# A change to a kernel

A Trainium2 kernel in raw Bass. Each change is traced through the code before it is run; then its result is given, and at the end why.

## The inputs

From the reference program:

~~~python
D_MODEL = 2048
BATCH = 1
SEQ = 256
DEPTH = 1
CHUNK = 64
HEAD_DIM = 64
N_Q_HEADS = 16
N_KV_HEADS = 4
Q_PER_KV = N_Q_HEADS // N_KV_HEADS
ATTN_WINDOW = 128
WIN_CHUNKS = ATTN_WINDOW // CHUNK
ATTN_WIDTH = N_Q_HEADS * HEAD_DIM
KV_WIDTH = N_KV_HEADS * HEAD_DIM
SGU_BLOCK = 128
SGU_GROUPS = 8
SGU_GROUP_DIM = 128
SGU_WIDTH = SGU_GROUPS * SGU_GROUP_DIM
SGU_OFFSET = ATTN_WIDTH + 2 * KV_WIDTH
IN_WIDTH = SGU_OFFSET + 2 * SGU_WIDTH
N_BRANCHES = 2
N_GROUPS = 4
EXPERTS_PER_GROUP = 8
N_EXPERTS = N_GROUPS * EXPERTS_PER_GROUP
TOP_K_IN_GROUP = 2
EXPERT_FF = 256
NORM_EPS = 1e-6
NEG_INF = -1e30
kernel_name = "hybrid_swa_sink_sgu_hmoe_block"
_drawn_inputs = setup_inputs
def setup_inputs(seed: int = 0) -> dict:
    key = jax.random.key(seed)
    ks = jax.random.split(key, 24)
    f32 = jnp.float32
    L, D = DEPTH, D_MODEL
    def nrm(k, shape, scale):
        return jax.random.normal(k, shape, f32) * scale
    return {
        "x": nrm(ks[0], (BATCH, SEQ, D), 1.0),
        "norm_mix_g": 1.0 + nrm(ks[1], (L, D), 0.02),
        "w_in": nrm(ks[2], (L, D, IN_WIDTH), D ** -0.5),
        "b_in": nrm(ks[3], (L, IN_WIDTH), 0.01),
        "attn_sinks": nrm(ks[4], (L, N_Q_HEADS), 0.5),
        "norm_v_g": 1.0 + nrm(ks[5], (L, SGU_WIDTH), 0.02),
        "w_spatial": nrm(ks[6], (L, SGU_GROUPS, SGU_BLOCK, SGU_BLOCK), SGU_BLOCK ** -0.5),
        "b_spatial": 1.0 + nrm(ks[7], (L, SGU_GROUPS, SGU_BLOCK), 0.1),
        "w_gate": nrm(ks[8], (L, D, N_BRANCHES * D), D ** -0.5),
        "b_gate": nrm(ks[9], (L, N_BRANCHES * D), 0.01),
        "w_branch_a": nrm(ks[10], (L, ATTN_WIDTH, D), ATTN_WIDTH ** -0.5),
        "w_branch_b": nrm(ks[11], (L, SGU_WIDTH, D), SGU_WIDTH ** -0.5),
        "w_out": nrm(ks[12], (L, D, D), D ** -0.5),
        "norm_ffn_g": 1.0 + nrm(ks[13], (L, D), 0.02),
        "w_router_group": nrm(ks[14], (L, D, N_GROUPS), D ** -0.5),
        "b_router_group": nrm(ks[15], (L, N_GROUPS), 0.01),
        "w_router_expert": nrm(ks[16], (L, D, N_EXPERTS), D ** -0.5),
        "b_router_expert": nrm(ks[17], (L, N_EXPERTS), 0.01),
        "w_e_gate": nrm(ks[18], (L, N_EXPERTS, D, EXPERT_FF), D ** -0.5),
        "w_e_up": nrm(ks[19], (L, N_EXPERTS, D, EXPERT_FF), D ** -0.5),
        "w_e_down": nrm(ks[20], (L, N_EXPERTS, EXPERT_FF, D), EXPERT_FF ** -0.5),
        "norm_final_g": 1.0 + nrm(ks[21], (D,), 0.02),
    }
def setup_inputs(seed=0):
    import zlib
    import numpy as np
    out = dict(_drawn_inputs(seed))
    spreads = {}
    factors = {'attn_sinks': 8.0,
     'b_gate': 7.261,
     'b_router_group': 43.125,
     'norm_final_g': 7.633,
     'b_in': 3.54,
     'norm_v_g': 3.661,
     'b_router_expert': 3.764}
    for name, (base, spread) in spreads.items():
        noise = np.random.default_rng([zlib.crc32(name.encode()), seed]).standard_normal(out[name].shape)
        drawn = base * np.exp(spread * noise) if base else spread * noise
        out[name] = __import__('jax').numpy.asarray(drawn.astype(out[name].dtype))
    for name, factor in factors.items():
        out[name] = (out[name] * factor).astype(out[name].dtype)
    return out
~~~

## The kernel

This version passes the check below. Parts that the changes do not touch are left out, as marked.

~~~python
from contextlib import ExitStack
import concourse.bass as bass
from concourse import mybir
F32 = mybir.dt.float32
F32R = mybir.dt.float32r
I32 = mybir.dt.int32
U32 = mybir.dt.uint32
ALU = mybir.AluOpType
ACT = mybir.ActivationFunctionType
AX_X = mybir.AxisListType.X
P = 128
KB = 1024
CHUNK, HEAD, Q_PER_KV = 64, 64, 4
COLS = 512
PIECE = 2048
ROUND = 4
EPS = 1e-6
DENSE_RAW, DENSE_PARTS = 4, 2
EXP_RAW, EXP_PARTS = 6, 3
LOWEST = -3.0e38
class Chain:
    def __init__(self, eng, sem, base=0):
        self.eng, self.sem, self.base, self.n = eng, sem, base, 0
# ... lines 24 to 31 left out
def build_trunk(nc, a, out):
    T, D = a["x"].shape[1], a["x"].shape[2]
    TT, KT = T // P, D // P
# ... lines 35 to 43 left out
    NG = a["w_router_group"].shape[2]
# ... lines 45 to 49 left out
    NC = D // COLS
    C_ROUND0 = A1 + A2
    D_ROUND0 = C_ROUND0 + 3 * NC
    DENSE = ROUND * (D_ROUND0 + NC)
# ... lines 54 to 56 left out
    with ExitStack() as ctx:
# ... lines 58 to 60 left out
        def at(name, kb, shape, dt=F32):
            nbytes = 4
            for n in shape[1:]:
                nbytes *= n
            assert kb * KB + nbytes <= room, name
            return nc.alloc_sbuf_tensor_at(name, shape, dt, offset=base + int(kb * KB))
        def sem(name):
            return ctx.enter_context(nc.semaphore(name))
        bank = [ctx.enter_context(nc.psum_tensor(f"bank{i}", [P, COLS], F32)) for i in range(8)]
        resid = at("resid", 0, [P, TT, D])
# ... lines 71 to 75 left out
        whi = at("whi", 16, [P, EXP_PARTS, PIECE], F32R)
        wlo = at("wlo", 40, [P, EXP_PARTS, PIECE], F32R)
        actT_hi = at("actT_hi", 64, [P, KT, T], F32R)
        actT_lo = at("actT_lo", 80, [P, KT, T], F32R)
        x2_hi = actT_hi[:].rearrange("p k t -> p (k t)").rearrange("p (t d) -> p t d", t=TT)
        x2_lo = actT_lo[:].rearrange("p k t -> p (k t)").rearrange("p (t d) -> p t d", t=TT)
# ... lines 82 to 86 left out
        y_out = at("y_out", 96, [P, TT, D])
        xraw = at("xraw", 128, [P, EXP_RAW, PIECE])
        x0 = at("x0", 128, [P, TT, D])
        xs0 = at("xs0", 144, [P, 4 * TT, KT // 4, P])
        g_rows = at("g_rows", 160, [2 * KT, P])
        sq0 = at("sq0", 168, [P, D])
        proj = at("proj", 128, [P, TT, IN_W])
        merged = at("merged", 128, [P, TT, D])
        sga = at("sga", 144, [P, TT, COLS])
        sgb = at("sgb", 148, [P, TT, COLS])
        gyb = at("gyb", 152, [P, TT, COLS])
# ... lines 98 to 102 left out
        s_act = at("s_act", 176, [P, FF])
        hid = at("hid", 177, [P, FF])
        hT_hi = at("hT_hi", 178, [P, 2, P], F32R)
# ... lines 106 to 112 stand in the diff
        sq_h = at("sq_h", 186, [P, COLS])
        bias_a = at("bias_a", 188, [P, COLS])
        bias_b = at("bias_b", 190, [P, COLS])
        ident = at("ident", 192, [P, P])
        ident_r = at("ident_r", 192.5, [P, P], F32R)
        before = at("before", 193, [P, P])
# ... lines 119 to 124 left out
        gbig = at("gbig", 196.875, [P, D])
# ... lines 126 to 134 left out
        ssq = small("ssq", [P, 4 * TT])
        ms = small("ms", [P, 4 * TT])
        rstd = small("rstd", [P, 4 * TT])
        gT = small("gT", [P, 2 * KT])
        credit = small("credit", [P, 16])
# ... lines 140 to 151 left out
        def rsmall(name, shape, dt=F32):
            t = small(name, shape, dt)
            assert small_at[0] <= 192, name
            return t
        small_at[0] = 188.25
# ... lines 157 to 162 stand in the diff
        gif = rsmall("gif", [P, TT, 8])
        ngm = rsmall("ngm", [P, TT])
        gexp = rsmall("gexp", [P, TT, NG])
        gsum = rsmall("gsum", [P, TT])
        gval = rsmall("gval", [P, TT])
        goh = rsmall("goh", [P, TT, NG])
        own = rsmall("own", [P, TT, NG, EPG])
        inl = rsmall("inl", [P, TT, EPG])
        em8 = rsmall("em8", [P, TT, 8])
        ei8 = rsmall("ei8", [P, TT, 8], U32)
        eif = rsmall("eif", [P, TT, 8])
        ed = rsmall("ed", [P, TT])
        ee = rsmall("ee", [P, TT])
        es1 = rsmall("es1", [P, TT])
        ew0 = rsmall("ew0", [P, TT])
        ew1 = rsmall("ew1", [P, TT])
        ca = rsmall("ca", [P, TT, EPG + 2])
        cb = rsmall("cb", [P, TT, EPG])
# ... lines 181 to 197 left out
        xraw_in = [sem(f"xraw_in{s}") for s in range(EXP_RAW)]
        bias_a_in, bias_b_in = sem("bias_a_in"), sem("bias_b_in")
        resid_in, g2_in, wr_in, br_in, gf_in = (sem(n) for n in ("resid_in", "g2_in", "wr_in", "br_in", "gf_in"))
        out_done = sem("out_done")
        hi_made, lo_made, piece_used = sem("hi_made"), sem("lo_made"), sem("piece_used")
        consts, ident_r_made, small_made = sem("consts"), sem("ident_r_made"), sem("small_made")
        ssq_made, mean_made, ms_made, rstd_made = (sem(n) for n in ("ssq_made", "mean_made", "ms_made", "rstd_made"))
# ... lines 205 to 222 left out
        x2_hi_made, x2_lo_made, lg_full = sem("x2_hi_made"), sem("x2_lo_made"), sem("lg_full")
# ... lines 224 to 226 left out
        cw_full = sem("cw_full")
        xg_full, xg_hi_made, xg_lo_made = sem("xg_full"), sem("xg_hi_made"), sem("xg_lo_made")
        silu_made, hid_made = sem("silu_made"), sem("hid_made")
# ... lines 230 to 236 stand in the diff
        def await_used(eng, n):
            eng.wait_ge(piece_used, n + (DENSE_PARTS + 1))
        def await_chunk(eng, t, full, n, last_piece):
            if t == 0:
                eng.wait_ge(full, n + 1)
            else:
                await_used(eng, last_piece)
# ... lines 244 to 248 left out
        out_v = out.rearrange("b (t p) d -> p (b t) d", p=P)
        def chunked(w):
            return w[0].rearrange("(k p) (c n) -> p k c n", p=P, n=COLS)
        w_in_v, w_gate_v, w_out_v = chunked(a["w_in"]), chunked(a["w_gate"]), chunked(a["w_out"])
        w_a_v, w_b_v = chunked(a["w_branch_a"]), chunked(a["w_branch_b"])
        b_in_v = a["b_in"].rearrange("a (c n) -> a c n", n=COLS)
# ... lines 255 to 261 left out
        def _(sp):
            def load_piece(r, k, view, kt, c):
                sp.wait_ge(lo_made, ROUND * r + k + 1)
# ... lines 265 to 267 left out
            def load_round(r, views):
                for k, (view, kt, c) in enumerate(views):
                    load_piece(r, k, view, kt, c)
            def full(view, c):
                return [(view, 4 * k, c) for k in range(4)]
# ... lines 273 to 278 left out
            for t in range(TT):
                for h in range(2):
                    cols = slice(h * D // 2, (h + 1) * D // 2)
                    sp.dma_start(x0[:, t, cols], x_v[:, t, cols]).then_inc(x_in[2 * t + h], 16)
# ... lines 283 to 303 left out
            for t in range(TT):
                sp.dma_start(resid[:, t, :], x_v[:, t, :]).then_inc(resid_in, 16)
            sp.wait_ge(yaT_lo_made, NKV)
            sp.dma_start(gbig[:], wide(a["norm_ffn_g"])).then_inc(g2_in, 16)
# ... lines 308 to 311 left out
            def load_expert(i, e, m, kind, k):
                s, use = m % EXP_RAW, PER_G // EXP_RAW * i + m // EXP_RAW
                if kind == "gu":
                    for h, view in enumerate((wg_v, wu_v)):
                        sp.dma_start(xraw[:, s, h * KB:(h + 1) * KB].rearrange("p (k f) -> p k f", f=FF),
                                     view[e, :, 4 * k:4 * k + 4, :]).then_inc(xraw_in[s], 16)
                else:
                    for h in range(2):
                        sp.dma_start(xraw[:, s, h * KB:(h + 1) * KB],
# ... lines 321 to 335 stand in the diff
                        load_expert(0, 1, m, "gu", m - 4)
            sp.wait_ge(hg_made, TT * NC)
            sp.dma_start(gbig[:], wide(a["norm_final_g"].rearrange("(a n) -> a n", a=1))).then_inc(gf_in, 16)
# ... lines 339 to 345 left out
            def load_at(i, e, j, q, kind, k):
                s = (4 + q) % EXP_RAW
                if kind == "gu":
                    for h, view in enumerate((wg_v, wu_v)):
                        sp.dma_start(xraw[:, s, h * KB:(h + 1) * KB].rearrange("p (k f) -> p k f", f=FF),
                                     view[e, :, 4 * k:4 * k + 4, :]).then_inc(xraw_in[s], 16)
                else:
                    for h in range(2):
                        sp.dma_start(xraw[:, s, h * KB:(h + 1) * KB],
                                     wd_v[e, :, k, h * KB:(h + 1) * KB]).then_inc(xraw_in[s], 16)
# ... lines 356 to 372 left out
            sp.wait_ge(ctl_made, 1)
            more = sp.value_load(ctl[0:1, 0:1], min_val=0, max_val=1)
# ... lines 375 to 384 stand in the diff
            pool.memset(ident[:], 0.0).then_inc(pool_order, 1)
            pool.memset(before[:], 1.0).then_inc(pool_order, 1)
# ... lines 387 to 396 left out
            pool.memset(credit[:, 15:16], 0.0).then_inc(consts, 1)
            def permuted(tile, chunk):
                return tile.rearrange("t (k p) -> t k p", p=P)[:, :, bass.ds(chunk * (COLS // KT), COLS // KT)]
            pool.wait_ge(g2_in, 16)
            with pool.Fori(0, NC) as n:
                for t in range(TT):
                    pool.wait_ge(acc_free, 2 * (A1 + A2 + NC) + 2 + 2 * n + t + 1)
                    cols = bass.ds(n * COLS, COLS)
# ... lines 405 to 413 stand in the diff
                act.wait_ge(arrived, 32 * use + 32)
                return act.activation(whi[:, slot, :], src, ACT.Copy)
            def dense_hi(r, k):
                act.wait_ge(piece_used, ROUND * r + k + 1)
                make_hi(k % DENSE_PARTS, raw_in[k], r, raw[:, k, :]).then_inc(hi_made, 1)
            def sum_squares(n, src, junk):
                act.activation(junk, src, ACT.Square, accum_out=ssq[:, n:n + 1]).then_inc(ssq_made, 1)
            def root(n):
                act.wait_ge(ms_made, n + 1)
                act.activation(rstd[:, n:n + 1], ms[:, n:n + 1], ACT.Sqrt).then_inc(rstd_made, 1)
            for u in range(8):
# ... lines 425 to 427 left out
                t, k4 = divmod(u, 4)
                act.activation(actT_hi[:, 4 * k4:4 * k4 + 4, t * P:(t + 1) * P], xs0[:, u, :, :],
                               ACT.Copy).then_inc(xT_hi_made, 1)
            act.activation(ident_r[:], ident[:], ACT.Copy).then_inc(ident_r_made, 1)
            dense_hi(0, 1)
            for t in range(TT):
                if t:
                    act.wait_ge(ssq_made, t)
# ... lines 436 to 443 left out
            def evac_heads(g):
# ... lines 445 to 453 left out
                act.activation(yaT_hi[:, bass.ds(2 * g, 2), :], yat[:], ACT.Copy).then_inc(yaT_hi_made, 1)
            def attention_a(g, r, first):
# ... lines 456 to 461 left out
                act.activation(qkv[:, :, 0:4 * HEAD], proj[:, :, bass.ds(4 * HEAD * g, 4 * HEAD)],
                               ACT.Copy).then_inc(qkv_made, 1)
                act.activation(qkv[:, :, 4 * HEAD:5 * HEAD], proj[:, :, bass.ds(HEAD * g + K_OFF, HEAD)],
                               ACT.Copy).then_inc(qkv_made, 1)
                act.activation(qkv[:, :, 5 * HEAD:6 * HEAD], proj[:, :, bass.ds(HEAD * g + V_OFF, HEAD)],
                               ACT.Copy).then_inc(qkv_made, 1)
                act.wait_ge(qkT_full, 3 * g + 3)
                for t in range(TT):
                    act.activation(qT[:, 2 * t:2 * t + 2, :, :].rearrange("p c h q -> p h c q"),
                                   bank[2 + t][0:HEAD, :].rearrange("p (h c q) -> p h c q", h=4, c=2),
                                   ACT.Copy).then_inc(qkT_made, 1)
                act.activation(kT[:], bank[4][0:HEAD, 0:T], ACT.Copy).then_inc(qkT_made, 1)
                dense_hi(r, 2)
                dense_hi(r, 3)
                for b in range(2):
                    act.wait_ge(max_made, 2 * g + b + 1)
                    for tile in range(4):
                        w = CHUNK if b == 0 and tile < 2 else P
                        act.activation(prob[b][:, tile, 0:w], bank[5 + b][:, tile * P:tile * P + w], ACT.Exp,
                                       bias=nmx[:, b, tile:tile + 1], scale=SCALE,
                                       accum_out=rsum[:, b, tile:tile + 1]).then_inc(a_att, 1)
# ... lines 483 to 486 left out
            def merged_hi(chunks):
                for u in range(2 * chunks.start, 2 * chunks.stop):
                    act.wait_ge(mT_full, u + 1)
                    n, t = divmod(u, TT)
                    act.activation(actT_hi[:, 4 * n:4 * n + 4, t * P:(t + 1) * P],
                                   bank[u][:].rearrange("p (k t) -> p k t", k=4), ACT.Copy).then_inc(mT_hi_made, 1)
            def rounds_c(n, r, first, last=False):
# ... lines 494 to 497 left out
                if first:
# ... lines 499 to 502 left out
                    for t in range(TT):
                        act.wait_ge(gelu_v, t + 1)
                        act.wait_ge(ssq_made, TT + t)
# ... lines 506 to 519 left out
                if first:
                    for u in range(4):
                        act.wait_ge(ybT_full, u + 1)
                        t, k4 = divmod(u, 2)
                        act.activation(ybT_hi[:, 4 * k4:4 * k4 + 4, t * P:(t + 1) * P],
                                       bank[4 + u][:].rearrange("p (k t) -> p k t", k=4),
                                       ACT.Copy).then_inc(ybT_hi_made, 1)
# ... lines 527 to 545 left out
            def residual_squares(n):
                for t in range(TT):
                    act.wait_ge(acc_free, 2 * (A1 + A2 + NC) + 2 + 2 * n + t + 1)
                    act.wait_ge(sq_h_made, 2 * n + t + 1)
                    act.activation(sq_h[:], resid[:, t, bass.ds(n * COLS, COLS)], ACT.Square,
                                   accum_out=ssq_h[:, t, bass.ds(n, 1)]).then_inc(sq_h_made, 1)
            def residual_turned(n):
                for t in range(TT):
                    act.wait_ge(hT_h_full, 2 * n + t + 1)
                    act.activation(hT[:, :, t * P:(t + 1) * P], bank[2 + t][:].rearrange("p (k t) -> p k t", k=4),
                                   ACT.Copy).then_inc(hT_h_made, 1)
            with act.Fori(1, NC) as n:
                dense_hi(n + D_ROUND0, 0)
                dense_hi(n + D_ROUND0, 1)
                for t in range(TT):
                    act.wait_ge(acc_free, 2 * (A1 + A2 + NC) + 2 * n + t + 1)
                    act.wait_ge(hT_h_made, 2 * n)
                    act.activation(h_chunk[:, t, :], resid[:, t, bass.ds(n * COLS - COLS, COLS)],
                                   ACT.Copy).then_inc(h_chunk_made, 1)
                residual_squares(n - 1)
# ... lines 566 to 580 stand in the diff
                               accum_out=gsum[:, t:t + 1]).then_inc(gexp_made, 1)
            act.wait_ge(ed_made, 1)
            act.activation(ee[:], ed[:], ACT.Exp).then_inc(ee_made, 1)
            def expert_hi(i, j, q):
                m = 6 * j - 2 + q
                act.wait_ge(piece_used, DENSE + PER_G * i + m)
                s = (4 + q) % EXP_RAW
                use = PER_G // EXP_RAW * i + j - (1 if q < 2 else 0)
                make_hi((4 + q) % EXP_PARTS, xraw_in[s], use, xraw[:, s, :]).then_inc(hi_made, 1)
            def hidden_hi(i, j):
                act.wait_ge(hT_full, EPG * i + j + 1)
                act.activation(hT_hi[:], bank[1][:, 0:T].rearrange("p (a b) -> p a b", a=2),
                               ACT.Copy).then_inc(hT_hi_made, 1)
            def silu(i, j):
                await_used(act, PER_G * i + (DENSE + 3) if isinstance(j, int) and j == 0 else
                           PER_G * i + 6 * j + (DENSE + 1))
                act.activation(s_act[:], bank[0][:, 0:FF], ACT.Silu, scale=cw[:, EPG:EPG + 1]).then_inc(silu_made, 1)
            def gathered_hi(i, chunks):
                for k4 in chunks:
                    b = GATHER_BANKS[k4]
                    act.wait_ge(xg_full, 4 * i + k4 + 1)
                    act.activation(xg_hi[:, 4 * k4:4 * k4 + 4, :], bank[b][:].rearrange("p (k t) -> p k t", k=4),
                                   ACT.Copy).then_inc(xg_hi_made, 1)
            def output_hi(i, chunks):
                for b in chunks:
                    if b < 3:
                        act.wait_ge(o_full, 3 * i + b + 1)
                    else:
# ... lines 609 to 621 stand in the diff
                if after_another:
                    output_hi(i - 1, range(2, 4))
                expert_hi(i, 1, 0)
                expert_hi(i, 1, 1)
                act.wait_ge(cw_made, i + 1)
                silu(i, 0)
                expert_hi(i, 1, 2)
                hidden_hi(i, 0)
                for q in range(3, 6):
                    expert_hi(i, 1, q)
                silu(i, 1)
                expert_hi(i, 2, 0)
                expert_hi(i, 2, 1)
                hidden_hi(i, 1)
                act.wait_ge(selT_full, i + 1)
                act.activation(selT[:], bank[6][:, 0:T], ACT.Copy).then_inc(selT_made, 1)
                for q in range(2, 6):
                    expert_hi(i, 2, q)
                silu(i, 2)
                with act.Fori(3, EPG) as j:
# ... lines 642 to 644 left out
                    for q in range(2, 6):
                        expert_hi(i, j, q)
                    silu(i, j)
                expert_hi(i, EPG, 0)
                expert_hi(i, EPG, 1)
                if another_follows:
                    expert_hi(i + 1, 0, 2)
                    gathered_hi(i + 1, range(0, 2))
                hidden_hi(i, EPG - 1)
                if another_follows:
                    gathered_hi(i + 1, range(2, 4))
# ... lines 656 to 659 left out
                group_a(i, True, True)
            group_a(NG - 1, True, False)
            act.wait_ge(ctl_made, 1)
# ... lines 663 to 673 stand in the diff
            order = Chain(dve, v_order)
            def dense_lo(r, k):
                dve.wait_ge(hi_made, ROUND * r + k + 1)
                s = k % DENSE_PARTS
                dve.tensor_tensor(wlo[:, s, :], raw[:, k, :], whi[:, s, :], ALU.subtract).then_inc(lo_made, 1)
# ... lines 679 to 686 stand in the diff
                                      ALU.mult, ALU.add).then_inc(mean_made, 1)
                    dve.wait_ge(mean_made, n + 1)
                    dve.reciprocal(ms[:, n:n + 1], ms[:, n:n + 1]).then_inc(ms_made, 1)
# ... lines 690 to 692 left out
            def gain(u):
                dve.wait_ge(xT_full, u + 1)
                k4 = u % 4
                dve.tensor_tensor(xs0[:, u, :, :], bank[u][:].rearrange("p (k t) -> p k t", k=4),
                                  gT[:, 4 * k4:4 * k4 + 4].to_broadcast([P, 4, P]), ALU.mult).then_inc(xs_made, 1)
            def xT_low(u):
                dve.wait_ge(xT_hi_made, u + 1)
                t, k4 = divmod(u, 4)
                part = (slice(None), slice(4 * k4, 4 * k4 + 4), slice(t * P, (t + 1) * P))
                dve.tensor_tensor(actT_lo[part], xs0[:, u, :, :], actT_hi[part], ALU.subtract).then_inc(xT_lo_made, 1)
# ... lines 703 to 717 left out
            def evac_proj(c):
                dve.wait_ge(bias_a_in, 16 * c + 16)
                dve.wait_ge(rstd_made, TT)
                for t in range(TT):
                    await_chunk(dve, t, acc_full, c, ROUND * c + 3)
                    dve.scalar_tensor_tensor(out=proj[:, t, bass.ds(c * COLS, COLS)], in0=bank[t][:],
                                             scalar=rstd[:, t:t + 1], in1=bias_a[:],
                                             op0=ALU.mult, op1=ALU.add).then_inc(acc_free, 1)
# ... lines 726 to 750 left out
            def heads_lo(g):
                dve.wait_ge(yaT_hi_made, g + 1)
                dve.tensor_tensor(yaT_lo[:, bass.ds(2 * g, 2), :], yat[:], yaT_hi[:, bass.ds(2 * g, 2), :],
                                  ALU.subtract).then_inc(yaT_lo_made, 1)
            def attention_v(g, r, first):
# ... lines 756 to 765 left out
                for b in range(2):
# ... lines 767 to 778 left out
                    dve.tensor_scalar(nmx[:, b, :], mx[:, b, :], -1.0, None, ALU.mult).then_inc(max_made, 1)
# ... lines 780 to 808 left out
            def merge_b(n):
                dve.wait_ge(gb_sig, n + 1)
                for t in range(TT):
                    await_chunk(dve, t, yb_full, n, ROUND * (3 * n + C_ROUND0 + 2) + 3)
                    dve.tensor_tensor(gyb[:, t, :], bank[6 + t][:], sgb[:, t, :], ALU.mult).then_inc(yb_free, 1)
                dve.wait_ge(yb_free, 2 * n + 4)
                for t in range(TT):
                    mg = merged[:, t, bass.ds(n * COLS, COLS)]
                    dve.tensor_tensor(mg, mg, gyb[:, t, :], ALU.add).then_inc(gyb_made, 1)
            def merged_lo(chunks):
                for u in range(2 * chunks.start, 2 * chunks.stop):
# ... lines 820 to 822 left out
                    dve.tensor_tensor(actT_lo[part], bank[u][:].rearrange("p (k t) -> p k t", k=4), actT_hi[part],
                                      ALU.subtract).then_inc(mT_lo_made, 1)
            def rounds_v(n, r, first, last=False):
# ... lines 826 to 834 left out
                if first:
                    inverse_mean(1, SGU_W)
                    dve.wait_ge(gv_in, 16)
                    for t in range(TT):
                        dve.wait_ge(rstd_made, TT + t + 1)
                        v = proj[:, t, VS_OFF:VS_OFF + SGU_W]
                        dve.scalar_tensor_tensor(out=v, in0=v, scalar=rstd[:, TT + t:TT + t + 1], in1=gv[:],
                                                 op0=ALU.mult, op1=ALU.mult).then_inc(vn_made, 1)
# ... lines 843 to 845 left out
                for t in range(TT):
# ... lines 847 to 849 left out
                    dve.scalar_tensor_tensor(out=sga[:, t, :], in0=bank[t][:], scalar=rstd[:, t:t + 1], in1=bias_a[:],
                                             op0=ALU.mult, op1=ALU.add).then_inc(acc_free, 1)
# ... lines 852 to 857 left out
                if first:
                    for u in range(4):
# ... lines 860 to 862 left out
                        dve.tensor_tensor(ybT_lo[:, 4 * k4:4 * k4 + 4, t * P:(t + 1) * P],
                                          bank[4 + u][:].rearrange("p (k t) -> p k t", k=4), hi,
                                          ALU.subtract).then_inc(ybT_lo_made, 1)
# ... lines 866 to 868 left out
                for t in range(TT):
                    await_chunk(dve, t, gb_full, n, ROUND * r + (ROUND + 3))
                    dve.scalar_tensor_tensor(out=sgb[:, t, :], in0=bank[2 + t][:], scalar=rstd[:, t:t + 1],
                                             in1=bias_b[:], op0=ALU.mult, op1=ALU.add).then_inc(gb_free, 1)
# ... lines 873 to 875 left out
                for t in range(TT):
                    await_chunk(dve, t, ya_full, n, ROUND * r + (2 * ROUND + 1))
                    dve.tensor_tensor(merged[:, t, bass.ds(n * COLS, COLS)], bank[4 + t][:], sga[:, t, :],
                                      ALU.mult).then_inc(ya_free, 1)
# ... lines 880 to 882 left out
            def gate_u(t):
                dve.wait_ge(gelu_u, t + 1)
                for g in range(SG):
                    u = proj[:, t, U_OFF + g * P:U_OFF + (g + 1) * P]
                    dve.wait_ge(mix_full, 2 * t + g // 4 + 1)
                    dve.scalar_tensor_tensor(out=u, in0=bank[4 + 2 * t + g // 4][:, (g % 4) * P:(g % 4 + 1) * P],
                                             scalar=bsT[:, g:g + 1], in1=u,
                                             op0=ALU.add, op1=ALU.mult).then_inc(yb_made, 1)
# ... lines 891 to 893 left out
            rounds_v(NC - 1, D_ROUND0 - 3, False, last=True)
            dense_lo(D_ROUND0, 0)
            merge_b(NC - 1)
            dense_lo(D_ROUND0, 1)
            merged_lo(range(2, 3))
# ... lines 899 to 904 stand in the diff
                    await_chunk(dve, t, acc_full, n + (A1 + A2 + NC), ROUND * n + (ROUND * D_ROUND0 + 3))
                    h = resid[:, t, bass.ds(n * COLS, COLS)]
                    dve.tensor_tensor(h, bank[t][:], h, ALU.add).then_inc(acc_free, 1)
            dve.wait_ge(wr_in, 32)
            dve.tensor_tensor(wr[:], wr[:], gT[:, KT:2 * KT].to_broadcast([P, KT, NR]), ALU.mult).then_inc(wr_made, 1)
# ... lines 910 to 914 left out
            def add_logits(n):
                dve.wait_ge(lg_full, n + 1)
                for t in range(TT):
                    dve.wait_ge(lgs_made, 2 * n + t + 1)
                    dve.tensor_tensor(lgs[:, t, :], bank[4][:, t * NR:(t + 1) * NR], lgs[:, t, :],
                                      ALU.add).then_inc(lgs_made, 1)
            dense_lo(D_ROUND0 + 1, 0)
            evac_out(0)
            for k in range(1, ROUND):
                dense_lo(D_ROUND0 + 1, k)
            with dve.Fori(2, NC) as n:
                dense_lo(n + D_ROUND0, 0)
                evac_out(n - 1)
# ... lines 928 to 933 stand in the diff
            dve.tensor_reduce(ssq[:, 2 * TT:3 * TT], ssq_h[:], AX_X, ALU.add).then_inc(ssq_made, TT)
            inverse_mean(2, D)
# ... lines 936 to 938 left out
            for t in range(TT):
                dve.wait_ge(rstd_made, 2 * TT + t + 1)
                order.mark(dve.scalar_tensor_tensor(out=lg[:, t, :], in0=lgs[:, t, :],
                                                    scalar=rstd[:, 2 * TT + t:2 * TT + t + 1], in1=br[:],
                                                    op0=ALU.mult, op1=ALU.add))
# ... lines 944 to 948 left out
            dve.tensor_scalar(ngm[:], gm8[:, :, 0], -1.0, None, ALU.mult).then_inc(gmax_made, 1)
# ... lines 950 to 957 left out
            def pick(i):
                for t in range(TT):
                    dve.tensor_scalar(sel[:, t, :], slot_no[:], pos[:, t, bass.ds(i, 1)], None,
                                      ALU.is_equal).then_inc(sel_made, 1)
# ... lines 962 to 971 left out
            dve.tensor_tensor(ed[:], em8[:, :, 1], em8[:, :, 0], ALU.subtract).then_inc(ed_made, 1)
# ... lines 973 to 1012 left out
            dve.tensor_tensor(cw_lo[:], ca[:], cw_hi[:], ALU.subtract).then_inc(cwparts_made, 1)
# ... lines 1014 to 1019 left out
            def expert_lo(i, j, q):
                m = 6 * j - 2 + q
                s, sp_ = (4 + q) % EXP_RAW, (4 + q) % EXP_PARTS
                dve.wait_ge(hi_made, DENSE + PER_G * i + m + 1)
                dve.tensor_tensor(wlo[:, sp_, :], xraw[:, s, :], whi[:, sp_, :], ALU.subtract).then_inc(lo_made, 1)
            def hidden_lo(i, j):
                dve.wait_ge(hT_hi_made, EPG * i + j + 1)
                dve.tensor_tensor(hT_lo[:], bank[1][:, 0:T].rearrange("p (a b) -> p a b", a=2), hT_hi[:],
                                  ALU.subtract).then_inc(hT_lo_made, 1)
            def hidden(i, j):
                dve.wait_ge(silu_made, EPG * i + j + 1)
                dve.scalar_tensor_tensor(out=hid[:], in0=bank[0][:, FF:2 * FF], scalar=cw[:, bass.ds(j, 1)],
                                         in1=s_act[:], op0=ALU.mult, op1=ALU.mult).then_inc(hid_made, 1)
            def gathered_lo(i, chunks):
                for k4 in chunks:
                    b = GATHER_BANKS[k4]
                    dve.wait_ge(xg_hi_made, 4 * i + k4 + 1)
                    dve.tensor_tensor(xg_lo[:, 4 * k4:4 * k4 + 4, :], bank[b][:].rearrange("p (k t) -> p k t", k=4),
                                      xg_hi[:, 4 * k4:4 * k4 + 4, :], ALU.subtract).then_inc(xg_lo_made, 1)
            def weights(i):
                dve.wait_ge(cw_full, i + 1)
                if not (isinstance(i, int) and i == 0):
                    dve.wait_ge(hid_made, EPG * i)
                dve.tensor_copy(cw[:], bank[7][:, 0:EPG + 2]).then_inc(cw_made, 1)
            def output_lo(i, chunks):
                for b in chunks:
                    dve.wait_ge(o_hi_made, 4 * i + b + 1)
                    cols = slice(b * COLS, (b + 1) * COLS)
                    dve.tensor_tensor(o_lo[:, cols], bank[2 + b][:], o_hi[:, cols], ALU.subtract).then_inc(o_lo_made, 1)
            def add(i, units, order):
                for u in units:
                    dst, b, t = order[u]
                    dve.wait_ge(scat_full, 8 * i + u + 1)
# ... lines 1053 to 1066 stand in the diff
                if after_another:
                    output_lo(i - 1, range(2, 4))
                expert_lo(i, 1, 0)
                expert_lo(i, 1, 1)
                dve.wait_ge(cw_made, i + 1)
                hidden(i, 0)
                if after_another:
                    add(i - 1, range(0, 4), SCATTER)
                expert_lo(i, 1, 2)
                hidden_lo(i, 0)
                if after_another:
                    add(i - 1, range(4, 6), SCATTER)
                for q in range(3, 6):
                    expert_lo(i, 1, q)
                if after_another:
                    add(i - 1, range(6, 8), SCATTER)
                hidden(i, 1)
                expert_lo(i, 2, 0)
# ... lines 1085 to 1089 left out
                for q in range(2, 6):
                    expert_lo(i, 2, q)
                hidden(i, 2)
                with dve.Fori(3, EPG) as j:
                    expert_lo(i, j, 0)
                    expert_lo(i, j, 1)
                    hidden_lo(i, j - 1)
                    for q in range(2, 6):
                        expert_lo(i, j, q)
                    hidden(i, j)
                expert_lo(i, EPG, 0)
                expert_lo(i, EPG, 1)
                if another_follows:
                    expert_lo(i + 1, 0, 2)
                    gathered_lo(i + 1, range(0, 2))
                hidden_lo(i, EPG - 1)
                if another_follows:
                    gathered_lo(i + 1, range(2, 4))
                    weights(i + 1)
# ... lines 1109 to 1114 stand in the diff
                group_v(i, True, True)
            group_v(NG - 1, True, False)
            dve.wait_ge(ctl_made, 1)
# ... lines 1118 to 1131 stand in the diff
                pe.matmul(o, x_hi, w_hi, start=start, stop=False)
                pe.matmul(o, x_lo, w_hi, start=False, stop=False)
                return pe.matmul(o, x_hi, w_lo, start=False, stop=stop)
# ... lines 1135 to 1151 left out
            def dense_piece(r, k, banks, x_hi, x_lo, kt, first, last, free, full, mid=None):
                pe.wait_ge(lo_made, DENSE_RAW + ROUND * r + k + 1)
                s = k % DENSE_PARTS
                for t in range(TT):
# ... lines 1156 to 1159 left out
                    for q in range(4):
                        cols = slice(q * COLS, (q + 1) * COLS)
# ... lines 1162 to 1164 left out
                    if last and t == 0:
                        mm.then_inc(full, 1)
# ... lines 1167 to 1324 left out
            for t in range(TT):
                pe.wait_ge(acc_free, 2 * (A1 + A2 + NC) + 2 + 2 * (NC - 1) + t + 1)
                turn_residual(t, resid, (NC - 1) * COLS)
            pe.wait_ge(lgs_made, 2 * NC)
            route(NC - 1)
            pe.wait_ge(goh_made, TT)
            pe.matmul(bank[2][:, 0:NG], before[:], goh[:, 0, :], start=True, stop=True).then_inc(rank_full, 1)
            pe.matmul(bank[3][:, 0:NG], before[:], goh[:, 1, :], start=True, stop=False)
# ... lines 1333 to 1339 stand in the diff
                s = (4 + q) % EXP_PARTS
                pe.wait_ge(lo_made, DENSE_RAW + DENSE + PER_G * i + m + 1)
                w_hi = whi[:, s, :].rearrange("p (u k f) -> p u k f", u=2, k=4)
                w_lo = wlo[:, s, :].rearrange("p (u k f) -> p u k f", u=2, k=4)
# ... lines 1344 to 1354 left out
            def down(i, j, start, stop):
                pe.wait_ge(hT_lo_made, EPG * i + j)
                for f in range(2):
# ... lines 1358 to 1362 left out
                    pe.wait_ge(lo_made, DENSE_RAW + DENSE + PER_G * i + m + 1)
                    for b in range(4):
                        cols = slice(b * COLS, (b + 1) * COLS)
                        mm = three(bank[2 + b][:], hT_hi[:, f, :], hT_lo[:, f, :], whi[:, s, cols], wlo[:, s, cols],
# ... lines 1367 to 1370 left out
            def turn_hidden(i, j):
                pe.wait_ge(hid_made, EPG * i + j + 1)
                for f in range(2):
                    mm = pe.transpose(bank[1][:, f * P:(f + 1) * P], hid[:, f * P:(f + 1) * P], ident[:])
# ... lines 1375 to 1380 stand in the diff
                        pe.wait_ge(xg_lo_made, 4 * i + 1)
                    for q in range(4):
                        kt = 4 * k4 + q
                        n = 0
                        for part in (x2_hi, x2_lo):
                            for t in range(TT):
                                mm = pe.matmul(bank[b][:, q * P:(q + 1) * P], part[:, t, kt * P:(kt + 1) * P],
                                               sel[:, t, :], start=(n == 0), stop=(n == 3))
                                n += 1
                    mm.then_inc(xg_full, 1)
# ... lines 1391 to 1399 left out
            def scatter(i, units, order):
                for u in units:
                    dst, b, t = order[u]
                    cols, tok = slice(b * COLS, (b + 1) * COLS), slice(t * P, (t + 1) * P)
                    pe.wait_ge(o_lo_made, 4 * i + max(b, dst - 2 if dst in OUT_BANKS else 0) + 1)
                    pe.matmul(bank[dst][:], selT[:, tok], o_hi[:, cols], start=True, stop=False)
# ... lines 1406 to 1412 stand in the diff
                if after_another:
                    pe.wait_ge(selT_made, i)
# ... lines 1415 to 1418 left out
                if after_another:
                    pe.wait_ge(added, 8 * (i - 1) + 6)
# ... lines 1421 to 1423 left out
                if after_another:
                    pe.wait_ge(added, 8 * (i - 1) + 7)
# ... lines 1426 to 1434 left out
                if another_follows:
                    pe.wait_ge(selT_made, i + 1)
                    if after_another:
                        pe.wait_ge(added, 8 * i)
# ... lines 1439 to 1458 left out
def kernel(**inputs):
# ... lines 1460 to 1465 left out
    for name in _INS:
        v = _np.ascontiguousarray(inputs[name])
        arrays[f"in_{name}"] = v
        views[name] = nc.dram_tensor(f"in_{name}", v.shape, _mybir.dt.from_np(v.dtype), kind="ExternalInput").ap()
# ... lines 1470 to 1474 left out
~~~

## The check

Each version is built for the chip and then run in the instruction-level simulator with its race detector on. The run must end, and the outputs must be finite and agree with the reference within bounds. A version can fail by a data race, a semaphore race, a deadlock, NaN or inf, wrong values, a read of memory that it has not written, or a refusal by the build. The simulator fills memory that was never written with NaN and refuses most reads of bytes that still belong to an earlier tile.

## Change 1, to the kernel above

~~~diff
--- before.py
+++ after.py
@@ -106,7 +106,7 @@
         hT_lo = at("hT_lo", 179, [P, 2, P], F32R)
         sel = at("sel", 180, [P, TT, P], F32R)
         selT = at("selT", 181, [P, T], F32R)
-        sq2 = at("sq2", 180, [P, D])
+        sq2 = at("sq2", 128, [P, D])
         hg = [at("hg0", 32, [P, D]), at("hg1", 56, [P, D])]
         h_chunk = at("h_chunk", 176, [P, TT, COLS])
         hT = at("hT", 182, [P, COLS // P, T])
@@ -157,6 +157,7 @@
         lg = rsmall("lg", [P, TT, NR])
         lgs = rsmall("lgs", [P, TT, NR])
         ssq_h = rsmall("ssq_h", [P, TT, NC])
+        ssq_f = rsmall("ssq_f", [P, TT, NC])
         gl8 = rsmall("gl8", [P, TT, 8])
         gm8 = rsmall("gm8", [P, TT, 8])
         gi8 = rsmall("gi8", [P, TT, 8], U32)
@@ -230,7 +231,7 @@
         hT_full, hT_hi_made, hT_lo_made = sem("hT_full"), sem("hT_hi_made"), sem("hT_lo_made")
         o_full, o_hi_made, o_lo_made = sem("o_full"), sem("o_hi_made"), sem("o_lo_made")
         scat_full, added = sem("scat_full"), sem("added")
-        y_made = sem("y_made")
+        sq_f_made, y_made = sem("sq_f_made"), sem("y_made")
         v_order, v_att, v_c, pool_order = sem("v_order"), sem("v_att"), sem("v_c"), sem("pool_order")
         a_att = sem("a_att")
         block = ctx.enter_context(nc.Block())
@@ -321,15 +322,16 @@
                                      wd_v[e, :, k, h * KB:(h + 1) * KB]).then_inc(xraw_in[s], 16)
             def await_slot(i, m):
                 sp.wait_ge(lo_made, DENSE_RAW + DENSE + PER_G * i + m - EXP_RAW + 1)
-            for n in range(NC):
+            load_round(D_ROUND0, full(w_out_v, 0))
+            for n in range(1, NC):
                 load_round(D_ROUND0 + n, full(w_out_v, n))
-                if n == 0:
+                if n == 1:
                     sp.wait_ge(mT_lo_made, 2 * NC)
                     sp.wait_ge(acc_free, 2 * (A1 + A2 + NC) + 2)
                     sp.wait_ge(gb_free, 2 * NC + 2)
                     sp.dma_start(br[:, 0:NG], wide(a["b_router_group"])).then_inc(br_in, 16)
                     sp.dma_start(br[:, NG:NR], wide(a["b_router_expert"])).then_inc(br_in, 16)
-                for m in range(2 * n, min(2 * n + 2, EXP_RAW)):
+                for m in range(2 * n - 2, 2 * n):
                     if m < 4:
                         load_expert(0, 0, m, "gu", m)
                     else:
@@ -375,10 +377,12 @@
             group = sp.value_load(ctl[0:1, 1:2], min_val=0, max_val=NG - 1)
             with sp.If(more == 1):
                 load_group(NG, group * EPG)
-            for t in range(TT):
-                sp.wait_ge(y_made, t + 1)
-                sp.dma_start(out_v[:, t, :], y_out[:, t, :]).then_inc(out_done, 16)
-            sp.wait_ge(out_done, 16 * TT)
+            for u in range(2 * TT):
+                t, h = divmod(u, 2)
+                cols = slice(h * D // 2, (h + 1) * D // 2)
+                sp.wait_ge(y_made, u + 1)
+                sp.dma_start(out_v[:, t, cols], y_out[:, t, cols]).then_inc(out_done, 16)
+            sp.wait_ge(out_done, 32 * TT)
         @block.gpsimd
         def _(pool):
             order = Chain(pool, pool_order)
@@ -405,9 +409,12 @@
                     pool.tensor_tensor(permuted(hg[t][:], n),
                                        resid[:, t, cols].rearrange("t (p k) -> t k p", k=KT),
                                        gbig[:, cols].rearrange("t (p k) -> t k p", k=KT), ALU.mult).then_inc(hg_made, 1)
-            for t in range(TT):
-                pool.wait_ge(x2_hi_made, t + 1)
-                pool.tensor_tensor(x2_lo[:, t, :], hg[t][:], x2_hi[:, t, :], ALU.subtract).then_inc(x2_lo_made, 1)
+            for u in range(2 * TT):
+                h, t = divmod(u, TT)
+                cols = slice(h * D // 2, (h + 1) * D // 2)
+                pool.wait_ge(x2_hi_made, u + 1)
+                pool.tensor_tensor(x2_lo[:, t, cols], hg[t][:, cols], x2_hi[:, t, cols],
+                                   ALU.subtract).then_inc(x2_lo_made, 1)
         @block.scalar
         def _(act):
             def make_hi(slot, arrived, use, src):
@@ -566,15 +573,20 @@
                 dense_hi(n + D_ROUND0, 2)
                 residual_turned(n - 1)
                 dense_hi(n + D_ROUND0, 3)
+            await_used(act, DENSE - 2)
+            make_hi(0, xraw_in[0], 0, xraw[:, 0, :]).then_inc(hi_made, 1)
             residual_turned(NC - 1)
             residual_squares(NC - 1)
             await_used(act, DENSE - 1)
-            for t in range(TT):
+            for u in range(2 * TT):
+                h, t = divmod(u, TT)
+                cols = slice(h * D // 2, (h + 1) * D // 2)
                 act.wait_ge(hg_made, TT * (NC - 1) + t + 1)
-                act.activation(x2_hi[:, t, :], hg[t][:], ACT.Copy).then_inc(x2_hi_made, 1)
-                if t == 0:
+                act.activation(x2_hi[:, t, cols], hg[t][:, cols], ACT.Copy).then_inc(x2_hi_made, 1)
+                if u == 1:
                     for t2 in range(TT):
                         root(2 * TT + t2)
+            make_hi(1, xraw_in[1], 0, xraw[:, 1, :]).then_inc(hi_made, 1)
             act.wait_ge(gmax_made, 1)
             for t in range(TT):
                 act.activation(gexp[:, t, :], lg[:, t, 0:NG], ACT.Exp, bias=ngm[:, t:t + 1],
@@ -609,13 +621,18 @@
                         await_used(act, PER_G * i + (DENSE + PER_G - 1))
                     act.activation(o_hi[:, b * COLS:(b + 1) * COLS], bank[2 + b][:], ACT.Copy).then_inc(o_hi_made, 1)
             def group_a(i, after_another, another_follows):
-                if not after_another:
+                if after_another:
+                    expert_hi(i, 0, 3)
+                elif i == 0:
+                    gathered_hi(i, range(2))
+                    act.wait_ge(x2_lo_made, 2 * TT)
+                else:
                     expert_hi(i, 0, 2)
+                    expert_hi(i, 0, 3)
                     gathered_hi(i, range(4))
-                expert_hi(i, 0, 3)
-                if isinstance(i, int) and i == 0:
-                    act.wait_ge(x2_lo_made, TT)
                 expert_hi(i, 0, 4)
+                if not after_another and i == 0:
+                    gathered_hi(i, range(2, 4))
                 if after_another:
                     output_hi(i - 1, range(0, 2))
                 expert_hi(i, 0, 5)
@@ -663,11 +680,15 @@
             more = act.value_load(ctl[0:1, 0:1], min_val=0, max_val=1)
             with act.If(more == 1):
                 group_a(NG, False, False)
-            act.wait_ge(small_made, 1)
-            for t in range(TT):
-                act.wait_ge(ssq_made, 3 * TT + t)
-                sum_squares(3 * TT + t, resid[:, t, :], sq2[:])
-            for t in range(TT):
+                act.wait_ge(added, 8 * NG + 8)
+            for t in range(TT):
+                for b in range(NC):
+                    act.wait_ge(added, 8 * (NG - 1) + 4 * t + b + 1)
+                    if t:
+                        act.wait_ge(sq_f_made, b + 1)
+                    cols = slice(b * COLS, (b + 1) * COLS)
+                    act.activation(sq2[:, cols], resid[:, t, cols], ACT.Square,
+                                   accum_out=ssq_f[:, t, b:b + 1]).then_inc(sq_f_made, 1)
                 root(3 * TT + t)
         @block.vector
         def _(dve):
@@ -679,8 +700,8 @@
             for n, (s, count) in enumerate(((lo_made, DENSE_RAW), (acc_free, 2), (gb_free, 2), (ya_free, 2), (yb_free, 2),
                                                 (hT_h_made, 2), (sq_h_made, 1))):
                 dve.memset(credit[:, n:n + 1], 0.0).then_inc(s, count)
-            def inverse_mean(k, width):
-                for t in range(TT):
+            def inverse_mean(k, width, tiles=range(TT)):
+                for t in tiles:
                     n = TT * k + t
                     dve.wait_ge(ssq_made, n + 1)
                     dve.tensor_scalar(ms[:, n:n + 1], ssq[:, n:n + 1], 1.0 / width, EPS,
@@ -899,6 +920,9 @@
             dense_lo(D_ROUND0, 2)
             merged_lo(range(3, 4))
             dense_lo(D_ROUND0, 3)
+            def first_lo(m):
+                dve.wait_ge(hi_made, DENSE + m + 1)
+                dve.tensor_tensor(wlo[:, m, :], xraw[:, m, :], whi[:, m, :], ALU.subtract).then_inc(lo_made, 1)
             def evac_out(n):
                 dve.wait_ge(resid_in, 16 * TT)
                 for t in range(TT):
@@ -928,6 +952,7 @@
                 add_logits(n - 2)
                 for k in range(1, ROUND):
                     dense_lo(n + D_ROUND0, k)
+            first_lo(0)
             evac_out(NC - 1)
             add_logits(NC - 2)
             dve.wait_ge(sq_h_made, TT * NC + 1)
@@ -1053,14 +1078,21 @@
                     h = resid[:, t, b * COLS:(b + 1) * COLS]
                     dve.tensor_tensor(h, bank[dst][:], h, ALU.add).then_inc(added, 1)
             def group_v(i, after_another, another_follows):
-                if not after_another:
-                    if isinstance(i, int) and i == NG:
-                        pick(i)
+                if after_another:
+                    expert_lo(i, 0, 3)
+                elif i == 0:
+                    first_lo(1)
+                    gathered_lo(i, range(2))
+                else:
+                    pick(i)
                     expert_lo(i, 0, 2)
+                    expert_lo(i, 0, 3)
                     gathered_lo(i, range(4))
                     weights(i)
-                expert_lo(i, 0, 3)
                 expert_lo(i, 0, 4)
+                if not after_another and i == 0:
+                    gathered_lo(i, range(2, 4))
+                    weights(i)
                 if after_another:
                     output_lo(i - 1, range(0, 2))
                 expert_lo(i, 0, 5)
@@ -1109,6 +1141,13 @@
                 else:
                     output_lo(i, range(4))
                     add(i, range(8), SCATTER_LAST)
+            def output_rows(t):
+                n = 3 * TT + t
+                dve.wait_ge(rstd_made, n + 1)
+                for h in range(2):
+                    cols = slice(h * D // 2, (h + 1) * D // 2)
+                    dve.scalar_tensor_tensor(out=y_out[:, t, cols], in0=resid[:, t, cols], scalar=rstd[:, n:n + 1],
+                                             in1=gbig[:, cols], op0=ALU.mult, op1=ALU.mult).then_inc(y_made, 1)
             dve.wait_ge(v_order, order.n)
             group_v(0, False, True)
             with dve.Fori(1, NG - 1) as i:
@@ -1118,14 +1157,15 @@
             more = dve.value_load(ctl[0:1, 0:1], min_val=0, max_val=1)
             with dve.If(more == 1):
                 group_v(NG, False, False)
-            dve.wait_ge(added, 8 * NG)
-            dve.memset(credit[:, 14:15], 0.0).then_inc(small_made, 1)
-            inverse_mean(3, D)
             dve.wait_ge(gf_in, 16)
             for t in range(TT):
-                dve.wait_ge(rstd_made, 3 * TT + t + 1)
-                dve.scalar_tensor_tensor(out=y_out[:, t, :], in0=resid[:, t, :], scalar=rstd[:, 3 * TT + t:3 * TT + t + 1], in1=gbig[:],
-                                         op0=ALU.mult, op1=ALU.mult).then_inc(y_made, 1)
+                dve.wait_ge(sq_f_made, NC * (t + 1))
+                n = 3 * TT + t
+                dve.tensor_reduce(ssq[:, n:n + 1], ssq_f[:, t, :], AX_X, ALU.add).then_inc(ssq_made, 1)
+                inverse_mean(3, D, range(t, t + 1))
+                if t == 0:
+                    output_rows(0)
+            output_rows(1)
         @block.tensor
         def _(pe):
             def three(o, x_hi, x_lo, w_hi, w_lo, start, stop):
@@ -1333,7 +1373,6 @@
             pe.matmul(bank[3][:, 0:NG], ones[:], goh[:, 0, :], start=False, stop=True).then_inc(rank_full, 1)
             pe.matmul(bank[4][:, 0:NG], ones[:], goh[:, 0, :], start=True, stop=False)
             pe.matmul(bank[4][:, 0:NG], ones[:], goh[:, 1, :], start=False, stop=True).then_inc(rank_full, 1)
-            pe.wait_ge(x2_lo_made, TT)
             pe.wait_ge(ident_r_made, 1)
             def gu_piece(i, j, q):
                 m = 6 * j - 2 + q
@@ -1375,6 +1414,7 @@
                 mm.then_inc(hT_full, 1)
             def gather(i, chunks):
                 pe.wait_ge(sel_made, TT * i + 2)
+                pe.wait_ge(x2_lo_made, TT if chunks.stop == 2 else 2 * TT)
                 for k4 in chunks:
                     b = GATHER_BANKS[k4]
                     if k4 == 3:
@@ -1406,7 +1446,8 @@
                     pe.matmul(bank[dst][:], selT[:, tok], o_lo[:, cols], start=False, stop=True).then_inc(scat_full, 1)
             def group_t(i, after_another, another_follows):
                 if not after_another:
-                    gather(i, range(4))
+                    gather(i, range(0, 2))
+                    gather(i, range(2, 4))
                     gather_weights(i)
                 pe.wait_ge(xg_lo_made, 4 * i + 4)
                 gate_up(i, 0, 2)
~~~

### Trace

1. The diff, hunk by hunk.
   - `sq2` moves from 180 KB to 128 KB (8 KB). `ssq_f` is new, 32 B per partition. Semaphore `sq_f_made` is new.
   - SP: the expert preloads into `xraw` slots 0..5 start one dense round later. The output store becomes four half-row DMAs, with final wait `32 * TT`.
   - Pool: `x2_lo` is made in four halves. ACT: `x2_hi` likewise, with weight pieces 0 and 1 split early through `make_hi(0..)` and `make_hi(1..)`.
   - ACT and DVE group prologues are reordered, and `first_lo` is added. PE: the `x2_lo_made` wait moves into `gather`, and the first gather is split in two.
   - Tail: squares per 512-column block into `ssq_f`, a `tensor_reduce`, then rows written per tile. `small_made` is no longer waited or incremented in the printed tail.

2. SP preloads. The old trips loaded m = 0,1 / 2,3 / 4,5 at n = 0,1,2; the new ones load the same pairs at n = 1,2,3. The guards `mT_lo_made`, `acc_free` and `gb_free` still precede the first `xraw` write, at n = 1. `load_round(D_ROUND0 + 1)` waits only for `lo_made` of earlier dense pieces, which need nothing from `xraw`. Slots and `xraw_in` counts are unchanged. Closed.

3. Does `make_hi(0, ...)` overwrite `whi` slot 0 too early? `dense_hi` for piece p waits `piece_used` >= p+1 and reuses the slot of piece p-2, so the count carries a credit of 2. `await_used(act, DENSE - 2)` waits for DENSE+1, which is piece DENSE-2 used. That piece has k = 2, slot 0. Slot 0 is at 16–24 KB for `whi` and 40–48 KB for `wlo`; `hg0` is at 32–40 and `hg1` at 56–64, so neither is touched. `hi_made` goes to DENSE+1, which is what `first_lo(0)` waits for (m = 0). `xraw_in[0]` >= 32 covers both half loads.

4. Can `first_lo(0)` before `evac_out(NC - 1)` deadlock? It needs PE to finish piece DENSE-2. That piece needs `dense_lo` of the last round, already issued on DVE before the loop ended. `residual_turned(NC - 2)` is issued on ACT before the new wait, and `add_logits(1)` is issued inside DVE's last trip. The PE lines of that round are left out; nothing printed makes piece DENSE-2 need `evac_out(3)`, whose own t = 1 wait is on the later piece DENSE-1. No cycle appears.

5. `make_hi(1, ...)` writes `whi` slot 1 (24–32 KB), last used by piece DENSE-1. `await_used(act, DENSE - 1)` stands before the x2 loop. It raises `hi_made` to DENSE+2; `first_lo(1)` waits for DENSE+2. The order of `hi_made` increments stays m = 0, 1, 2 and so does `lo_made`. Closed.

6. x2 halves. With `divmod(u, TT)` the order is (h0,t0), (h0,t1), (h1,t0), (h1,t1) on both ACT and Pool. ACT waits `hg_made` 7 or 8, after which all columns of `hg[t]` exist. Pool waits `x2_hi_made` u+1, which matches each half. `root(4)` and `root(5)` now run after u = 1. They need `ms_made` 5 and 6, from `inverse_mean(2, D)`, fed by `sq_h_made` >= 9 after `residual_squares(NC - 1)`, earlier on ACT. DVE needs no x2 half for that.

7. Does `gather(0, range(0, 2))` read an unwritten half? k4 = 0,1 gives kt 0..7, columns 0..1023, exactly half 0 of D/2 = 1024. The wait is `TT` = 2, so (h0,t0) and (h0,t1) are done. `range(2, 4)` waits 4. Any other stop value also waits 4. The bytes ACT and Pool may still write are half 1. Closed.

8. Is `hg` overwritten while Pool reads it? Part slot 2 is first written by `expert_hi(0, 0, 4)`, since (4+4) % 3 = 2. ACT waits `x2_lo_made` 2*TT = 4 first. DVE writes `wlo` slot 2 (over `hg1`) only after `hi_made` DENSE+3, so it follows. `make_hi(1)` and `gathered_hi(0, range(2))` precede that wait but do not write slot 2.

9. Group 0 progress. PE gathers chunks 0,1; ACT makes hi; DVE makes lo after `first_lo(1)`. PE chunk 3 needs `xg_lo_made` 1, given by `gathered_lo(0, range(2))`, which DVE issues before `expert_lo(0, 0, 4)`. ACT then does piece m = 2 and chunks 2,3. DVE follows the same order, then `weights(0)` on `cw_full` 1 from `gather_weights`. `expert_hi(0, 0, 5)` needs `piece_used` DENSE+3, that is piece m = 0 used. PE reaches it after `xg_lo_made` 4, issued on DVE before its own `expert_lo(0, 0, 5)`. No cycle.

10. Other groups. With `after_another`, the sequence 3, 4, outputs, 5 is what it was. `i == 0` is evaluated only when `after_another` is false, so never on a register. For i = NG pieces 2 and 3 precede the gather; `piece_used` for m = 1 needs only the previous group. `pick(NG)` stays first on DVE.

11. `sq2` at 128–136 KB lies over `xraw` slot 0. Is a reader left? The first square waits `added` >= 8*(NG-1)+1. That increment follows a scatter, which follows `o_lo_made`, which follows every `down` and hence every `lo_made` of the last group. So DVE's reads of `xraw` and the DMAs are finished. If the extra group runs, ACT waits `added` 8*NG+8 inside the `If`. For t = 1, `sq_f_made` >= b+1 orders the rewrite of each `sq2` block.

12. `ssq_f`: 32 B. The printed `rsmall` tiles total 1680 B with it, from 188.25 KB toward 192 KB (3840 B). The hidden rest is not printed; growth is small. Its writer is `accum_out`, and its reader waits `NC * (t + 1)`. All eight columns are written.

13. Does ACT read `resid` before its add? The wait 4*t+b+1 is right only if `SCATTER_LAST` lists unit 4t+b as (dst, b, t). That list is left out. The group NG-1 adds follow it, so a b-major list would give a race between the square and an add. The printed lines do not decide this.

14. Tail counts. `ssq_made` is 6 before; the reduce makes 7, `inverse_mean(3, D, range(0, 1))` waits 7, `ms_made` goes to 7, `root(6)` follows, and `output_rows(0)` waits `rstd_made` 7. ACT proceeds to t = 1 squares; DVE waits `sq_f_made` 8. No cycle. Removing `added` 8*NG on DVE: its reads of `resid` tile t follow `sq_f_made`, which follows the adds ACT waited for. `y_out` writes come after DVE's own waits on every `scat_full` unit, so PE has finished reading gather and output tiles.

15. Stores. `y_made` increments run t0h0, t0h1, t1h0, t1h1, equal to `divmod(u, 2)`. Four DMAs of 16 give 64 = `32 * TT`. The printed wait on `small_made` is gone together with its increment.

16. Weighing. Every count and overlap that is printed closes. The riskiest access is ACT's early read of `resid` blocks, closed by `act.wait_ge(added, 8 * (NG - 1) + 4 * t + b + 1)` provided the hidden `SCATTER_LAST` is tile-major. If it is not, the first failure would be a data race. The early `whi` slot 0 write is closed by `await_used(act, DENSE - 2)`. A pass is the forecast.

Verdict before the run: it passes the check (chance of passing: 81 in 100).

### Result

The version passed the check.

## Why change 1 passed

A near version read memory that it had not written, or went out of bounds:

~~~text
RuntimeError: Attempt to read data for sbuf tensor selT_86 (id: 44) accessed memory that's potentially conflicting with
  - sq2_87 (line 66, 
~~~

From that version to this one:

~~~diff
--- before.py
+++ after.py
@@ -107,5 +107,5 @@
         sel = at("sel", 180, [P, TT, P], F32R)
         selT = at("selT", 181, [P, T], F32R)
-        sq2 = at("sq2", 180, [P, D])
+        sq2 = at("sq2", 128, [P, D])
         hg = [at("hg0", 32, [P, D]), at("hg1", 56, [P, D])]
         h_chunk = at("h_chunk", 176, [P, TT, COLS])
~~~

The squares of the output norm now start while the last scatters still run. ACT's first square waits for `added` >= `8 * (NG - 1) + 4 * t + b + 1`, which is 25 at t = 0, b = 0. That is one add of the last group, and seven of its eight scatter units may still have to read `selT`.

`sq2 = at("sq2", 128, [P, D])` keeps this right. Its 8 KB are 128 to 136, slot 0 of `xraw`. The last group's additions come after its `lo_made` pieces on DVE, so those reads are over. An extra group refills `xraw`, but then ACT first waits `act.wait_ge(added, 8 * NG + 8)`.

The near version differs only in leaving `sq2` at 180. Block 0 of 512 fp32 columns is then 180 to 182, all of `sel` (180 to 181) and `selT` (181 to 182). The message names a read of `selT` conflicting with `sq2`. The reader is likely `pe.matmul(bank[dst][:], selT[:, tok], ...)` in `scatter`; the message does not name the pair of instructions.

The kernel before the change also had `sq2` at 180. There `dve.wait_ge(added, 8 * NG)`, passed on through `small_made`, held every square until all scatters had been read. The rule, that bytes may not be reused while an old reader remains, comes from the code's addresses and the message.

On a chip. No chip run of this version is shown, and a pass in the simulator leaves that open.

The trace in hindsight. The forecast was right. Step 11 decided it: it places `sq2` over `xraw` slot 0, shows the readers finished before `added` reaches 25, and covers the extra group. It does not mention `selT`, the tile that the old place would have broken, and step 16 ranks another access as riskiest.

Step 13 rested on the left-out `SCATTER_LAST`; the pass settles, for the simulator, that ACT's block reads of `resid` follow their adds. Step 4 rested on left-out PE lines, and the run ended without a deadlock. Step 12's 1680 B recounts correctly, the rest of that region was not printed, and the build accepted it.

To carry over. When a change replaces a wait for all work by waits per block, list every tile that shares bytes with the scratch output of the early instructions, and check that each one's last reader comes before the first new wait, also on the optional extra-group path.
